# Feed-forward up-projection: the seven-product scheme starts one chunk earlier, with the first-pair schedule reordered on the scalar, vector and tensor engines

A Trainium2 kernel in raw Bass, reviewed for correctness before it was run.

## The reference

~~~python
import math
import jax, jax.numpy as jnp
from jax import lax
import numpy as np
D_MODEL = 1024
BATCH = 1
SEQ = 512
DEPTH = 4
N_MIXERS = 3
N_ATTN_LAYERS = (DEPTH + 2) // 3
N_CONV_LAYERS = (DEPTH + 1) // 3
N_POOL_LAYERS = DEPTH // 3
N_HEADS = 8
HEAD_DIM = D_MODEL // N_HEADS // 2
ROT_DIM = HEAD_DIM // 4
ROPE_THETA = 500000.0
Q_BLOCK = 128
LAMBDA_STD = 0.1
CONV_WIDTH = 31
POOL_WINDOWS = (2, 4, 8, 16)
N_POOL_GROUPS = len(POOL_WINDOWS)
POOL_GROUP = D_MODEL // N_POOL_GROUPS
D_FF = int(math.ceil(8 * D_MODEL / 3 / 256) * 256)
ALPHA = float((2 * DEPTH) ** 0.25)
BETA = float((8 * DEPTH) ** -0.25)
LN_EPS = 1e-5
kernel_name = 'hybrid_diffattn_conformer_pool_deepnorm'
def _layer_norm(x, g, b):
    x32 = x.astype(jnp.float32)
    mu = jnp.mean(x32, axis=-1, keepdims=True)
    var = jnp.mean(jnp.square(x32 - mu), axis=-1, keepdims=True)
    y = (x32 - mu) * lax.rsqrt(var + LN_EPS) * g.astype(jnp.float32) + b.astype(jnp.float32)
    return y.astype(x.dtype)
def _rms_norm(x, g):
    x32 = x.astype(jnp.float32)
    y = x32 * lax.rsqrt(jnp.mean(jnp.square(x32), axis=-1, keepdims=True) + LN_EPS) * g.astype(jnp.float32)
    return y.astype(x.dtype)
def _rope_tables(seq, dtype):
    inv_freq = ROPE_THETA ** (-jnp.arange(0, ROT_DIM, 2, dtype=jnp.float32) / ROT_DIM)
    pos = jnp.arange(seq, dtype=jnp.float32)
    ang = pos[:, None] * inv_freq[None, :]
    return jnp.cos(ang).astype(dtype), jnp.sin(ang).astype(dtype)
def _partial_rope(x, cos, sin):
    half = ROT_DIM // 2
    c = cos[None, :, None, None, :]
    s = sin[None, :, None, None, :]
    x1 = x[..., :half]
    x2 = x[..., half:ROT_DIM]
    return jnp.concatenate([x1 * c - x2 * s, x2 * c + x1 * s, x[..., ROT_DIM:]], axis=-1)
def _diff_attention(x, wqkv, wo, lam, subln_g, cos, sin, lambda_init):
    B, S, _ = x.shape
    qkv = x @ wqkv
    q, k, v = jnp.split(qkv, 3, axis=-1)
    q = _partial_rope(q.reshape(B, S, N_HEADS, 2, HEAD_DIM), cos, sin)
    k = _partial_rope(k.reshape(B, S, N_HEADS, 2, HEAD_DIM), cos, sin)
    v = v.reshape(B, S, N_HEADS, 2 * HEAD_DIM)
    lam32 = lam.astype(jnp.float32)
    lam_full = (jnp.exp(jnp.sum(lam32[0] * lam32[1])) - jnp.exp(jnp.sum(lam32[2] * lam32[3]))
                + lambda_init)
    scale = HEAD_DIM ** -0.5
    n_blocks = S // Q_BLOCK
    q_blocks = q.reshape(B, n_blocks, Q_BLOCK, N_HEADS, 2, HEAD_DIM).transpose(1, 0, 2, 3, 4, 5)
    starts = jnp.arange(n_blocks, dtype=jnp.int32) * Q_BLOCK
    k_pos = jnp.arange(S, dtype=jnp.int32)
    def one_block(args):
        q_blk, start = args
        s = jnp.einsum('bqhmd,bkhmd->bhmqk', q_blk, k).astype(jnp.float32) * scale
        q_pos = start + jnp.arange(Q_BLOCK, dtype=jnp.int32)
        causal = k_pos[None, :] <= q_pos[:, None]
        s = jnp.where(causal, s, -1e30)
        p = jax.nn.softmax(s, axis=-1)
        a = p[:, :, 0] - lam_full * p[:, :, 1]
        return jnp.einsum('bhqk,bkhe->bqhe', a.astype(v.dtype), v)
    o = lax.map(one_block, (q_blocks, starts))
    o = o.transpose(1, 0, 2, 3, 4).reshape(B, S, N_HEADS, 2 * HEAD_DIM)
    o = _rms_norm(o, subln_g) * (1.0 - lambda_init)
    return o.reshape(B, S, N_HEADS * 2 * HEAD_DIM) @ wo
def _conformer_conv(x, pw1_w, pw1_b, dw_w, dw_b, ln_g, ln_b, pw2_w, pw2_b):
    h = x @ pw1_w + pw1_b
    a, gate = jnp.split(h, 2, axis=-1)
    h = a * jax.nn.sigmoid(gate)
    h = lax.conv_general_dilated(
        h, dw_w[:, None, :].astype(h.dtype), window_strides=(1,),
        padding=[(CONV_WIDTH - 1, 0)],
        dimension_numbers=('NWC', 'WIO', 'NWC'),
        feature_group_count=D_MODEL) + dw_b
    h = jax.nn.silu(_layer_norm(h, ln_g, ln_b))
    return h @ pw2_w + pw2_b
def _multiscale_pool(x, pool_w, pool_b, pool_scale):
    B, S, D = x.shape
    x32 = x.astype(jnp.float32)
    csum = jnp.concatenate([jnp.zeros((B, 1, D), jnp.float32), jnp.cumsum(x32, axis=1)], axis=1)
    t_idx = jnp.arange(S, dtype=jnp.int32)
    outs = []
    for g, w in enumerate(POOL_WINDOWS):
        cg = csum[..., g * POOL_GROUP:(g + 1) * POOL_GROUP]
        upper = cg[:, 1:]
        lower = jnp.concatenate([jnp.zeros((B, w - 1, POOL_GROUP), jnp.float32),
                                 cg[:, :S - w + 1]], axis=1)
        count = jnp.minimum(t_idx + 1, w).astype(jnp.float32)[None, :, None]
        outs.append((upper - lower) / count)
    pooled = (jnp.concatenate(outs, axis=-1) - x32).astype(x.dtype)
    y = jnp.einsum('bsgc,gcd->bsgd', pooled.reshape(B, S, N_POOL_GROUPS, POOL_GROUP), pool_w)
    return (y.reshape(B, S, D) + pool_b) * pool_scale
def _swiglu(x, w13, w2):
    h = x @ w13
    g, u = jnp.split(h, 2, axis=-1)
    return (jax.nn.silu(g) * u) @ w2
def setup_inputs(seed: int = 0) -> dict:
    key = jax.random.key(seed)
    ks = jax.random.split(key, 24)
    D = D_MODEL
    f32 = jnp.float32
    nrm = lambda k, shape, s: jax.random.normal(k, shape, f32) * s
    return {
        'x': nrm(ks[0], (BATCH, SEQ, D), 1.0),
        'attn_wqkv': nrm(ks[1], (N_ATTN_LAYERS, D, 3 * D), D ** -0.5),
        'attn_wo': nrm(ks[2], (N_ATTN_LAYERS, D, D), BETA * D ** -0.5),
        'attn_lambda': nrm(ks[3], (N_ATTN_LAYERS, 4, HEAD_DIM), LAMBDA_STD),
        'attn_subln_g': 1.0 + nrm(ks[4], (N_ATTN_LAYERS, 2 * HEAD_DIM), 0.02),
        'conv_pw1_w': nrm(ks[5], (N_CONV_LAYERS, D, 2 * D), D ** -0.5),
        'conv_pw1_b': nrm(ks[6], (N_CONV_LAYERS, 2 * D), 0.02),
        'conv_dw_w': nrm(ks[7], (N_CONV_LAYERS, CONV_WIDTH, D), CONV_WIDTH ** -0.5),
        'conv_dw_b': nrm(ks[8], (N_CONV_LAYERS, D), 0.02),
        'conv_ln_g': 1.0 + nrm(ks[9], (N_CONV_LAYERS, D), 0.02),
        'conv_ln_b': nrm(ks[10], (N_CONV_LAYERS, D), 0.02),
        'conv_pw2_w': nrm(ks[11], (N_CONV_LAYERS, D, D), BETA * D ** -0.5),
        'conv_pw2_b': nrm(ks[12], (N_CONV_LAYERS, D), 0.02),
        'pool_w': nrm(ks[13], (N_POOL_LAYERS, N_POOL_GROUPS, POOL_GROUP, POOL_GROUP), BETA * POOL_GROUP ** -0.5),
        'pool_b': nrm(ks[14], (N_POOL_LAYERS, D), 0.02),
        'pool_scale': 1.0 + nrm(ks[15], (N_POOL_LAYERS, D), 0.1),
        'ffn_w13': nrm(ks[16], (DEPTH, D, 2 * D_FF), D ** -0.5),
        'ffn_w2': nrm(ks[17], (DEPTH, D_FF, D), BETA * D_FF ** -0.5),
        'ln1_g': 1.0 + nrm(ks[18], (DEPTH, D), 0.02),
        'ln1_b': nrm(ks[19], (DEPTH, D), 0.02),
        'ln2_g': 1.0 + nrm(ks[20], (DEPTH, D), 0.02),
        'ln2_b': nrm(ks[21], (DEPTH, D), 0.02),
    }
def reference(x, attn_wqkv, attn_wo, attn_lambda, attn_subln_g,
              conv_pw1_w, conv_pw1_b, conv_dw_w, conv_dw_b, conv_ln_g, conv_ln_b,
              conv_pw2_w, conv_pw2_b, pool_w, pool_b, pool_scale,
              ffn_w13, ffn_w2, ln1_g, ln1_b, ln2_g, ln2_b):
    cos, sin = _rope_tables(x.shape[1], x.dtype)
    for i in range(DEPTH):
        mixer, j = i % N_MIXERS, i // N_MIXERS
        if mixer == 0:
            lambda_init = 0.8 - 0.6 * math.exp(-0.3 * i)
            h = _diff_attention(x, attn_wqkv[j], attn_wo[j], attn_lambda[j], attn_subln_g[j],
                                cos, sin, lambda_init)
        elif mixer == 1:
            h = _conformer_conv(x, conv_pw1_w[j], conv_pw1_b[j], conv_dw_w[j], conv_dw_b[j],
                                conv_ln_g[j], conv_ln_b[j], conv_pw2_w[j], conv_pw2_b[j])
        else:
            h = _multiscale_pool(x, pool_w[j], pool_b[j], pool_scale[j])
        x = _layer_norm(ALPHA * x + h, ln1_g[i], ln1_b[i])
        x = _layer_norm(ALPHA * x + _swiglu(x, ffn_w13[i], ffn_w2[i]), ln2_g[i], ln2_b[i])
    return x
_drawn_inputs = setup_inputs
def setup_inputs(seed=0):
    import zlib
    import numpy as np
    out = dict(_drawn_inputs(seed))
    spreads = {}
    factors = {'attn_lambda': 5.94,
     'attn_subln_g': 22.256,
     'conv_pw1_b': 8.0,
     'conv_dw_b': 8.0,
     'conv_ln_g': 24.937,
     'conv_ln_b': 23.495,
     'conv_pw2_b': 4.548,
     'pool_b': 4.57,
     'pool_scale': 3.584}
    for name, (base, spread) in spreads.items():
        noise = np.random.default_rng([zlib.crc32(name.encode()), seed]).standard_normal(out[name].shape)
        drawn = base * np.exp(spread * noise) if base else spread * noise
        out[name] = __import__('jax').numpy.asarray(drawn.astype(out[name].dtype))
    for name, factor in factors.items():
        out[name] = (out[name] * factor).astype(out[name].dtype)
    return out
~~~

## The kernel before

This version passed the check below.

Parts that the change does not touch are left out, as marked.

~~~python
import math
from contextlib import ExitStack
import numpy as np
import concourse.bass as bass
from concourse import mybir
D, SEQ, DEPTH = 1024, 512, 4
P = 128
KD = D // P
TB = SEQ // P
BANK = 512
HEADS, HD = 8, 64
ROT = HD // 4
CONV_W = 31
PAD = CONV_W - 1
WINDOWS = (2, 4, 8, 16)
DFF = int(math.ceil(8 * D / 3 / 256) * 256)
FC = DFF // P
ALPHA = float((2 * DEPTH) ** 0.25)
EPS = 1e-5
RING = 4
LEAD = 2
TAIL = 4
ORDER = (2, 3, 0, 1)
UNIT = 8 * P
IN_ORDER = (0, 1, 2, 3)
CHAINS = KD // 2
SUB = 32
ROWS = P // SUB
BLOCKS = CONV_W * ROWS
PER_PAIR = -(-BLOCKS // (KD - 2))
SEVEN_FROM, SEVEN_TO = 3, FC
SEVENS = SEVEN_TO - SEVEN_FROM
HALF = SEQ // 2
MIXER = ("attention", "convolution", "pooling")
UNITS = {"attention": (("v", KD), ("qk", 2 * HEADS), ("wo", KD)),
         "convolution": (("pw1", 2 * KD), ("pw2", KD)),
         "pooling": ()}
def lambda_init(i):
    return 0.8 - 0.6 * math.exp(-0.3 * i)
def tap_starts(stream):
    return [CONV_W * n for n in range(len(range(stream, CHAINS, 2)) + 1)]
def turned_chunk(r, q):
    return CHAINS + (q - r) % ROWS
def order_of(n):
    around_pooling = n // 2 < DEPTH and (MIXER[n // 2 % 3] == "pooling" and n % 2 == 0
                                         or n % 2 == 1 and n // 2 + 1 < DEPTH and MIXER[(n // 2 + 1) % 3] == "pooling")
    return IN_ORDER if around_pooling else ORDER
def to_pooling(b):
    return b % 2 == 0 and 0 < b < 2 * DEPTH and MIXER[b // 2 % 3] == "pooling"
def turned_before(b):
    return sum(TB for k in range(b) if not to_pooling(k))
def first_units():
    at, n = {}, 0
    for i in range(DEPTH):
        for stage, count in UNITS[MIXER[i % 3]] + (("up", 2 * FC), ("down", FC)):
            at[i, stage] = n
            n += count
    return at, n
AHEAD = 2
AHEAD_STAGES = ("v", "pw1", "up")
def ahead_starts():
    at, _ = first_units()
    return sorted(n for (i, stage), n in at.items() if stage in AHEAD_STAGES and (stage, MIXER[i % 3]) != ("up", "pooling"))
def ahead_place(u):
    for n, start in enumerate(ahead_starts()):
        if start <= u < start + AHEAD:
            return n, u - start
    return None
def ring_number(u):
    at, _ = first_units()
    behind_sevens = sum(at[i, "down"] <= u for i in range(DEPTH))
    return u - AHEAD * sum(start <= u for start in ahead_starts()) + behind_sevens * (-2 * SEVENS % RING)
def slot_user_before(u):
    place = ahead_place(u)
    if place:
        return ahead_starts()[place[0] - 1] + place[1] if place[0] else None
    for before in range(u - RING, -1, -1):
        if not ahead_place(before) and ring_number(before) == ring_number(u) - RING:
            return before
    return u - RING if u >= RING else None
def form_order():
    order = []
    for p in range(SEVENS):
        if p == 0:
            order += [(p, f) for f in ("A11", "S2", "A12", "S1", "S3")]
        else:
            order += [(p, "A11"), (p - 1, "A22"), (p - 1, "S4"), (p, "A12"), (p, "S2"), (p, "S1"), (p, "S3")]
    return order + [(SEVENS - 1, "A22"), (SEVENS - 1, "S4")]
FORM_NUMBER = {f: n + 1 for n, f in enumerate(form_order())}
FORMS = len(FORM_NUMBER)
G_A1, G_S1, G_S23, G_A22, G_S4 = range(5)
FORM_GROUP = {"A11": G_A1, "A12": G_A1, "S1": G_S1, "S2": G_S23, "S3": G_S23, "A22": G_A22, "S4": G_S4}
FORM_PLACE = {"A11": (0, 0), "A12": (0, 1), "S2": (1, 0), "S3": (1, 1), "A22": (2, 0), "S4": (2, 1), "S1": (3, 0)}
T3, T1, T2, T4 = range(4)
LOW_PLACE = (1, 0, 2, 3)
def up_bank(i, stage):
    return 4 if order_of(2 * i + (stage == "up") - 1) == ORDER else 0
def first_half(b):
    return slice(2 * P, SEQ) if order_of(b - 1) == ORDER else slice(0, 2 * P)
def second_half(b):
    return slice(0, 2 * P) if order_of(b - 1) == ORDER else slice(2 * P, SEQ)
def column_layout():
    at, n = {}, 0
    for j in range((DEPTH + 2) // 3):
        at["subln_g", j] = n
        n += 1
    for j in range((DEPTH + 1) // 3):
        for name, count in (("pw1_b", 2 * KD), ("dw_b", KD), ("dw_w", CONV_W * KD), ("turned_b", ROWS)):
            at[name, j] = n
            n += count
    return at, n
C_IDENT, C_MASK, C_COS, C_SIN = 0, P, 2 * P, 2 * P + SEQ
C_ALL = C_SIN + SEQ
T_TURN, T_SMALL, T_ALL = 0, 2 * P, 2 * P + SUB
GROUPS = len(WINDOWS)
EDGE = max(WINDOWS)
B_FIRST, B_EDGE = GROUPS * P, 2 * GROUPS * P
B_ALL = B_EDGE + GROUPS * EDGE
def build(nc, x, wqkv, wo, lam, pw1, cln_g, cln_b, pw2, pw2_b, pool_w, pool_b, pool_s, w13, w2, g1, b1, g2, b2,
          columns, constants, bands, turns, out):
    f32, f32r, bf16 = mybir.dt.float32, mybir.dt.float32r, mybir.dt.bfloat16
    ALU, ACT, AX = mybir.AluOpType, mybir.ActivationFunctionType, mybir.AxisListType
# ... lines 123 to 125 left out
    def sb(name, shape, dt=f32):
        return ctx.enter_context(nc.sbuf_tensor(name, shape, dt))
    def sem(name):
        return ctx.enter_context(nc.semaphore(name))
# ... lines 130 to 132 left out
    diffT = sb("diffT", [P, 2, SEQ])
    f_hi = nc.alloc_sbuf_tensor_at("f_hi", [P, AHEAD, UNIT], f32r, offset=shared0)
    f_lo = nc.alloc_sbuf_tensor_at("f_lo", [P, AHEAD, UNIT], f32r, offset=shared0 + AHEAD * UNIT * 4)
    t_hi = nc.alloc_sbuf_tensor_at("t_hi", [P, 4, 4, HALF], f32r, offset=shared0)
    x_nat = sb("x_nat", [P, TB, D])
    xT_hi = sb("xT_hi", [P, KD, SEQ], f32r)
    xT_lo = sb("xT_lo", [P, KD, SEQ], f32r)
    hid = sb("hid", [P, FC * SEQ])
    raw = sb("raw", [P, RING, UNIT])
    shared3 = -(-nc.sbuf_base // 32) * 32
# ... lines 143 to 193 left out
    cln_g_rows, cln_b_rows = mix_gb[:, 0, :], hid[:, dw0 + KD * SEQ:dw0 + KD * SEQ + D]
    t_raw = hid[:, (FC - 8) * SEQ:FC * SEQ].rearrange("p (f k n) -> p f k n", f=4, k=4)
    turn_ident = lam_all.rearrange("p j n -> p (j n)")[:, 0:T_ALL]
    warm = sb("warm", [P, 1])
# ... lines 198 to 202 left out
    ps = ctx.enter_context(nc.psum_tensor("ps", [P, 8, BANK], f32))
    T_BANK, S_BANK = 3, 4
# ... lines 205 to 244 left out
    def gated_before(i, stage):
        n = 0
        for j in range(i):
            n += FC + (KD if MIXER[j % 3] == "convolution" else 0)
        return n + (KD if stage == "up" and MIXER[i % 3] == "convolution" else 0)
    def chunks_before(i, stage):
        n = 0
        for j in range(i + 1):
# ... lines 253 to 256 left out
            if j < i:
                n += FC
        return n
    def weight_hi(u):
# ... lines 261 to 267 left out
    def seven_units(i, p):
        return tuple(unit0[i, "up"] + 2 * (SEVEN_FROM + p) + h for h in range(2))
    def seven_slot(i, q):
        return ring_number(unit0[i, "up"] + 2 * SEVEN_TO + q) % RING
    def form(tiles, i, f):
        q, h = FORM_PLACE[f]
# ... lines 274 to 287 left out
    def _(sp):
# ... lines 289 to 317 left out
        def load_up(i):
            u0 = unit0[i, "up"]
            for c in range(FC):
                for h in range(2):
                    u = u0 + 2 * c + h
                    src = by_columns(w13[i], h * DFF + c * P)
                    if SEVEN_FROM <= c - 2 < SEVEN_TO:
                        p = SEVENS * i + c - 2 - SEVEN_FROM
                        sp.wait_ge(form_lo[G_S4], p + 1)
                        sp.wait_ge(form_lo[G_S1], p + 1)
                        sp.dma_start(raw[:, u % RING, :].rearrange("p (k n) -> p k n", n=P), src).then_inc(raw_loaded[u % RING], 16)
                    else:
                        load(u, src)
        def load_down(i):
            u0 = unit0[i, "down"]
            sp.wait_ge(form_lo[G_S4], SEVENS * (i + 1) - 1)
            sp.wait_ge(form_lo[G_S1], SEVENS * (i + 1) - 1)
            for c in range(2):
                sp.dma_start(raw[:, (u0 + c) % RING, :], by_rows(w2[i], c)).then_inc(raw_loaded[(u0 + c) % RING], 16)
            sp.wait_ge(form_lo[G_S4], SEVENS * (i + 1))
            sp.wait_ge(form_lo[G_S1], SEVENS * (i + 1))
            with sp.Fori(0, FC // RING) as it:
                for c in range(RING):
                    load(u0 + 2 + c, by_rows(w2[i], it * RING + (2 + c)), it)
# ... lines 342 to 355 left out
        for i in range(DEPTH):
            j = i // 3
            mixer = MIXER[i % 3]
            if mixer == "attention":
                for c in range(0 if i else RING, KD):
                    load_v(i, c)
                load_pairs(wqkv[j], unit0[i, "qk"], HEADS, 0, D)
                load_rows(wo[j], unit0[i, "wo"], KD)
            elif mixer == "convolution":
                load_pairs(pw1[j], unit0[i, "pw1"], KD, 0, D)
                load_rows(pw2[j], unit0[i, "pw2"], KD)
# ... lines 367 to 377 left out
    def _(pool):
# ... lines 379 to 386 left out
        for i in range(DEPTH):
            mixer = MIXER[i % 3]
            for half, (g, b) in enumerate(((g1, b1), (g2, b2))):
                n = 2 * i + half
# ... lines 391 to 394 left out
                if half == 1 and i + 1 < DEPTH and MIXER[(i + 1) % 3] == "convolution":
# ... lines 396 to 398 left out
                    pool.dma_start(turn_ident, turns).then_inc(turn_loaded, 16)
                if half == 0 and mixer == "attention":
                    with pool.Fori(0, HEADS) as h:
                        pool.wait_ge(o_ms_done, h + (heads + 1))
                        nc.gpsimd.tensor_tensor(o_rstd[:, :], o_ms[:, :], neg_half[:, :], ALU.pow).then_inc(o_rstd_done, 1)
                    heads += HEADS
                if half == 1:
                    pool.wait_ge(xT_hi_done, turned_before(n + 1))
                    pool.wait_ge(xT_lo_done, turned_before(n + 1))
                    for p in range(SEVENS):
# ... lines 409 to 414 left out
                        if m:
                            pool.wait_ge(form_lo[G_S23], m)
                        nc.gpsimd.tensor_tensor(s23[:, 0, :], low[:, 0:BANK], top[:, 0:BANK], ALU.subtract).then_inc(form_sum, 1)
                        pool.wait_ge(form_sum, 4 * m + 2)
                        nc.gpsimd.tensor_tensor(s23[:, 1, :], low[:, BANK:2 * BANK], s23[:, 0, :], ALU.subtract).then_inc(form_sum, 1)
                        pool.wait_ge(form_lo[G_A1], m + 1)
                        nc.gpsimd.tensor_tensor(top[:, BANK:2 * BANK], top[:, BANK:2 * BANK], s23[:, 0, :], ALU.subtract).then_inc(form_sum, 1)
                if to_pooling(n + 1):
# ... lines 423 to 441 left out
                    for k in range(2):
                        nc.gpsimd.tensor_tensor(pool_wt[:, k, :], pool_wt[:, k, :], mix_gb[:, 0, :], ALU.mult).then_inc(pool_scaled, 1)
                if half == 0 and mixer == "convolution":
                    pool.wait_ge(mix_loaded, 16)
                    pool.dma_start(cln_g_rows, cln_g[i // 3:i // 3 + 1, :].to_broadcast([P, D])).then_inc(mix_loaded, 16)
# ... lines 447 to 462 left out
    def _(act):
# ... lines 464 to 481 left out
        def up(i, stage, n, func, bias, beside=None):
            u0, g0, bank = unit0[i, stage], gated_before(i, stage), up_bank(i, stage)
            which = 0 if stage == "up" else 1
            last_done = (lambda: None)
            def pair(c, it=None):
                for k in range(1 if c == 0 else 0, 2):
                    split_w(u0 + 2 * c + LEAD + k, it)
# ... lines 489 to 494 left out
                kind = dict(bias=bias(c)) if bias else {}
                nc.scalar.activation(gate[:, c % 2, :], ps[:, bank + 2 * (c % 2) + which, :], func, **kind).then_inc(gate_done, 1)
            def activated(c):
                act.wait_ge(w_used, u0 + 2 * c + which + 1)
                if g0 + c >= 2:
                    act.wait_ge(gated, g0 + c - 1)
                nc.scalar.activation(gate[:, c % 2, :], ps[:, bank + 2 * (c % 2) + which, :], func).then_inc(gate_done, 1)
            def turned_hi(r):
                act.wait_ge(t_sum_done, 4 * i + r + 1)
                nc.scalar.activation(t_hi[:, (T3, T1, T2, T4)[r], :, :], t_raw[:, (T3, T1, T2, T4)[r], :, :], ACT.Copy).then_inc(t_hi_done, 1)
            def form_high(p, g):
                m, (ug, uu) = SEVENS * i + p, seven_units(i, p)
                top, low = raw[:, ug % RING, :], raw[:, uu % RING, :]
                if g == G_A1:
                    act.wait_ge(raw_loaded[ug % RING], loaded(ug))
                    free, src, to = "A12", top, w_hi[:, seven_slot(i, 0), :]
                elif g == G_S1:
                    act.wait_ge(form_sum, 4 * m + 1)
                    free, src, to = "S1", low[:, 0:BANK], form(w_hi, i, "S1")
                elif g == G_S23:
                    act.wait_ge(form_sum, 4 * m + 3)
                    free, src, to = "S3", s23[:, :, :].rearrange("p h n -> p (h n)"), w_hi[:, seven_slot(i, 1), :]
                elif g == G_A22:
                    act.wait_ge(raw_loaded[uu % RING], loaded(uu))
                    free, src, to = "A22", low[:, BANK:2 * BANK], form(w_hi, i, "A22")
                else:
                    act.wait_ge(form_sum, 4 * m + 4)
                    free, src, to = "S4", top[:, BANK:2 * BANK], form(w_hi, i, "S4")
                if p:
                    act.wait_ge(form_used, used(i, p - 1, free))
                else:
                    act.wait_ge(w_used, u0 + 2 * SEVEN_FROM - RING + {"A12": 1, "S3": 2, "A22": 3, "S4": 3, "S1": 4}[free])
                nc.scalar.activation(to, src, ACT.Copy).then_inc(form_hi[g], 1)
            def keep_first(p):
                act.wait_ge(form_used, used(i, p, "A11"))
                if p > 1:
                    act.wait_ge(c21_done, SEVENS * i + p - 1)
                nc.scalar.activation(sums_kept(i)[0][:, p % 2, :], ps[:, seven_bank(i), 0:HALF], ACT.Copy).then_inc(kept, 1)
            def first_tokens(p):
                c = SEVEN_FROM + p
                act.wait_ge(form_used, used(i, p, "A12"))
                act.wait_ge(gated, g0 + c - 1)
                nc.scalar.activation(gate[:, c % 2, 0:HALF], ps[:, seven_bank(i), 0:HALF], func).then_inc(head_done, 1)
            def last_tokens(p):
                c = SEVEN_FROM + p
                act.wait_ge(c12_done, SEVENS * i + p + 1)
                nc.scalar.activation(gate[:, c % 2, HALF:SEQ], gate[:, c % 2, HALF:SEQ], func).then_inc(gate_done, 1)
            if bias is None:
                for k in range(AHEAD + 1, 2 * SEVEN_FROM):
                    split_w(u0 + k)
                activated(0)
                activated(1)
                for r in range(4):
                    turned_hi(r)
                form_high(0, G_A1)
                form_high(0, G_S23)
                activated(SEVEN_FROM - 1)
                form_high(0, G_A22)
                form_high(0, G_S4)
                form_high(0, G_S1)
                keep_first(0)
                first_tokens(0)
                for p in range(1, SEVENS):
                    form_high(p, G_A1)
                    form_high(p, G_S1)
                    form_high(p, G_S23)
                    keep_first(p)
                    form_high(p, G_A22)
                    form_high(p, G_S4)
                    last_tokens(p - 1)
                    first_tokens(p)
                after, last = u0 + 2 * SEVEN_TO, SEVENS - 1
                act.wait_ge(form_used, used(i, last, "A12"))
                split_w(after)
                act.wait_ge(form_used, used(i, last, "S1"))
                act.wait_ge(gated, g0 + 1)
                split_a(hid[:, 0:SEQ], 0)
                act.wait_ge(form_used, used(i, last, "S3"))
                split_w(after + 1)
                act.wait_ge(gated, g0 + 2)
                split_a(hid[:, SEQ:2 * SEQ], 1)
                last_tokens(last)
                act.wait_ge(form_used, used(i, last, "S4"))
                act.wait_ge(gated, g0 + n)
            else:
                for c in range(n):
                    pair(c)
        def down(i, stage, n, base, arrived):
            u0 = unit0[i, stage]
# ... lines 584 to 603 left out
        def blocks(i, half):
# ... lines 605 to 614 left out
            if to_pooling(b):
                act.wait_ge(a_lo_done, chunks_before(i, "down") + FC)
            elif half or MIXER[i % 3] != "pooling":
                for k in range(AHEAD):
                    split_w(next_unit(i, half) + k)
            squares(0)
            for s in range(TB):
                if s < TB - 1:
                    squares(s + 1)
                if s == TB - 1 and to_pooling(b):
                    for k in range(AHEAD):
                        split_w(next_unit(i, half) + k)
                elif s == TB - 1:
                    split_w(next_unit(i, half) + AHEAD)
                transposed(b, s)
        transposed(0, 0)
        split_w(0)
        transposed(0, 1)
        for k in range(1, AHEAD + 1):
            split_w(k)
        transposed(0, 2)
        transposed(0, 3)
        heads = 0
        for i in range(DEPTH):
            mixer = MIXER[i % 3]
            if mixer == "attention":
                for c in range(1, KD):
                    split_w(unit0[i, "v"] + c + LEAD)
# ... lines 643 to 743 left out
                blocks(i, 0)
            elif mixer == "convolution":
                c0 = col["pw1_b", i // 3] + KD
                w_at, b_at = col["dw_w", i // 3] + CHAINS * CONV_W, col["turned_b", i // 3]
# ... lines 748 to 784 left out
    def _(dve):
# ... lines 786 to 922 left out
        for i in range(DEPTH):
            mixer = MIXER[i % 3]
            if mixer == "attention":
# ... lines 926 to 933 left out
                PER = 2 * (4 * 2 + 2)
# ... lines 935 to 1040 left out
            elif mixer == "convolution":
# ... lines 1042 to 1067 left out
                ALONE, PACE = 8, 6
# ... lines 1069 to 1131 left out
            u0, g0 = unit0[i, "up"], gated_before(i, "up")
            bank = up_bank(i, "up")
            def pair(c, it=None):
                for k in range(1 if c == 0 else 0, 2):
                    split_w(u0 + 2 * c + LEAD + k, it)
                dve.wait_ge(gate_done, (0 if it is None else it * 2) + (g0 + c + 1))
                dve.wait_ge(w_used, (0 if it is None else it * RING) + (u0 + 2 * c + 2))
                dst = hid[:, c * SEQ:(c + 1) * SEQ] if it is None else hid[:, bass.ds(it * (2 * SEQ) + c * SEQ, SEQ)]
                nc.vector.tensor_tensor(dst, gate[:, c % 2, :], ps[:, bank + 2 * (c % 2) + 1, :], ALU.mult).then_inc(gated, 1)
            def gating(c):
                dve.wait_ge(gate_done, g0 + c + 1)
                dve.wait_ge(w_used, u0 + 2 * c + 2)
                nc.vector.tensor_tensor(hid[:, c * SEQ:(c + 1) * SEQ], gate[:, c % 2, :], ps[:, bank + 2 * (c % 2) + 1, :], ALU.mult).then_inc(gated, 1)
            def tokens_whole():
                turns = turned_before(2 * i + 2)
                dve.wait_ge(xT_hi_done, turns)
                dve.wait_ge(xT_lo_done, turns)
                for r, (k0, at) in enumerate(((4, HALF), (0, HALF), (0, 0), (4, 0))):
                    nc.vector.tensor_tensor(t_raw[:, r, :, :], xT_hi[:, k0:k0 + 4, at:at + HALF].bitcast(f32),
                                            xT_lo[:, k0:k0 + 4, at:at + HALF].bitcast(f32), ALU.add).then_inc(t_raw_done, 1)
            def token_sums():
                r22, r12, r11, r21 = (t_raw[:, r, :, :] for r in range(4))
                dve.wait_ge(t_raw_done, 4 * i + 2)
# ... lines 1155 to 1161 left out
                nc.vector.tensor_tensor(r21, r21, r11, ALU.subtract).then_inc(t_sum_done, 1)
            def turned_lo(r):
                dve.wait_ge(t_hi_done, 4 * i + r + 1)
                nc.vector.tensor_tensor(t_lo[:, LOW_PLACE[r], :, :], t_raw[:, r, :, :], t_hi[:, r, :, :].bitcast(f32), ALU.subtract).then_inc(t_lo_done, 1)
            def form_low(p, g):
                m, (ug, uu) = SEVENS * i + p, seven_units(i, p)
                top, low = raw[:, ug % RING, :], raw[:, uu % RING, :]
                dve.wait_ge(form_hi[g], m + 1)
                if g == G_A1:
                    src, hi, to = top, w_hi[:, seven_slot(i, 0), :], w_lo[:, seven_slot(i, 0), :]
                elif g == G_S23:
                    src, hi, to = s23[:, :, :].rearrange("p h n -> p (h n)"), w_hi[:, seven_slot(i, 1), :], w_lo[:, seven_slot(i, 1), :]
                else:
                    f = {G_S1: "S1", G_A22: "A22", G_S4: "S4"}[g]
                    src = {G_S1: low[:, 0:BANK], G_A22: low[:, BANK:2 * BANK], G_S4: top[:, BANK:2 * BANK]}[g]
                    hi, to = form(w_hi, i, f), form(w_lo, i, f)
                nc.vector.tensor_tensor(to, src, hi.bitcast(f32), ALU.subtract).then_inc(form_lo[g], 1)
            X, Y, Z = seven_bank(i), seven_bank(i) + 1, seven_bank(i) + 2
            firsts, (u2, u3) = sums_kept(i)[0], (sums_kept(i)[1][:, h, :] for h in range(2))
            def make_u2(p):
                dve.wait_ge(kept, SEVENS * i + p + 1)
                dve.wait_ge(form_used, used(i, p, "S2"))
                nc.vector.tensor_tensor(u2, firsts[:, p % 2, :], ps[:, Y, 0:HALF], ALU.add).then_inc(u2_done, 1)
            def make_u3_c22(p):
                c = SEVEN_FROM + p
                dve.wait_ge(form_used, used(i, p, "S3"))
                nc.vector.tensor_tensor(u3, firsts[:, p % 2, :], ps[:, Y, 0:HALF], ALU.add).then_inc(u3_done, 1)
                dve.wait_ge(u3_done, SEVENS * i + p + 1)
                nc.vector.tensor_tensor(hid[:, c * SEQ + HALF:(c + 1) * SEQ], u3, ps[:, Z, 0:HALF], ALU.add).then_inc(c22_done, 1)
            def make_c21(p):
                c = SEVEN_FROM + p
                dve.wait_ge(form_used, used(i, p, "A22"))
                nc.vector.tensor_tensor(hid[:, c * SEQ:c * SEQ + HALF], firsts[:, p % 2, :], ps[:, Y, 0:HALF], ALU.add).then_inc(c21_done, 1)
            def make_c12(p):
                c = SEVEN_FROM + p
                dve.wait_ge(form_used, used(i, p, "S4"))
                dve.wait_ge(u2_done, SEVENS * i + p + 1)
                nc.vector.tensor_tensor(gate[:, c % 2, HALF:SEQ], u2, ps[:, Z, 0:HALF], ALU.add).then_inc(c12_done, 1)
            def gating_seven(p):
                c = SEVEN_FROM + p
                dve.wait_ge(gate_done, g0 + c + 1)
                dve.wait_ge(c21_done, SEVENS * i + p + 1)
                dve.wait_ge(c22_done, SEVENS * i + p + 1)
                both = hid[:, c * SEQ:(c + 1) * SEQ]
                nc.vector.tensor_tensor(both, gate[:, c % 2, :], both, ALU.mult).then_inc(gated, 1)
            split_w(u0 + AHEAD + 1)
            if mixer == "pooling":
                tokens_whole()
            for k in range(AHEAD + 2, 2 * SEVEN_FROM - 1):
                split_w(u0 + k)
            if mixer != "pooling":
                tokens_whole()
            gating(0)
            token_sums()
            split_w(u0 + 2 * SEVEN_FROM - 1)
            for r in range(4):
                turned_lo(r)
            form_low(0, G_A1)
            gating(SEVEN_FROM - 2)
            form_low(0, G_S23)
            form_low(0, G_A22)
            form_low(0, G_S4)
            gating(SEVEN_FROM - 1)
            form_low(0, G_S1)
            make_u2(0)
            for p in range(1, SEVENS):
                form_low(p, G_A1)
                make_u3_c22(p - 1)
                form_low(p, G_S1)
                form_low(p, G_S23)
                make_c21(p - 1)
                form_low(p, G_A22)
                make_c12(p - 1)
                form_low(p, G_S4)
                gating_seven(p - 1)
                make_u2(p)
            after, last = u0 + 2 * SEVEN_TO, SEVENS - 1
            split_w(after)
            split_a(hid[:, 0:SEQ], 0, chunks_before(i, "down") + 1)
            make_u3_c22(last)
            split_w(after + 1)
            if to_pooling(2 * i + 2):
                dve.wait_ge(form_lo[G_S23], SEVENS * (i + 1))
                nc.vector.memset(zeros[:, :], 0.0).then_inc(zeroed, 1)
            make_c21(last)
            split_a(hid[:, SEQ:2 * SEQ], 1, chunks_before(i, "down") + 2)
            make_c12(last)
            gating_seven(last)
            down(i, "down", FC, 0)
            blocks(i, 1, unit0[i, "down"] + FC - 1)
    @block.tensor
    def _(pe):
# ... lines 1254 to 1257 left out
        def split_ready(u, it=None):
            step = 0 if it is None else it * RING
            pe.wait_ge(w_hi_done, step + (u + 1))
            pe.wait_ge(w_lo_done, step + (u + 1))
        def up_unit(u, bank, it=None, part=None):
            if not part:
                split_ready(u, it)
            ks = range(KD) if part is None else range(part * KD // 4, (part + 1) * KD // 4)
            for k in ks:
                w = [x[:, k * P:(k + 1) * P] for x in (weight_hi(u), weight_lo(u))]
                m = exact(ps[:, bank, :], w, (xT_hi[:, k, :], xT_lo[:, k, :]), k == 0, k == KD - 1)
            if part in (None, 3):
                m.then_inc(w_used, 1)
        def up_columns(u, bank, at):
            split_ready(u)
            for k in range(KD):
                w = [x[:, k * P:(k + 1) * P] for x in (weight_hi(u), weight_lo(u))]
                m = exact(ps[:, bank, at], w, (xT_hi[:, k, at], xT_lo[:, k, at]), k == 0, k == KD - 1)
            return m
        def up(i, stage, n, first_down=None):
            u0, g0, bank = unit0[i, stage], gated_before(i, stage), up_bank(i, stage)
            b = 2 * i + (stage == "up")
            def pair(c, it=None):
                if g0 + c >= 2:
                    pe.wait_ge(gated, (0 if it is None else it * 2) + (g0 + c - 1))
                for s in range(2):
                    up_unit(u0 + 2 * c + s, bank + 2 * (c % 2) + s, it)
            turned(b)
            for k in range(AHEAD + 1):
                up_columns(u0 + k, bank + k, second_half(b)).then_inc(w_used, 1)
            up_unit(u0 + AHEAD + 1, bank + AHEAD + 1)
            X, Y, Z = seven_bank(i), seven_bank(i) + 1, seven_bank(i) + 2
            def tokens(f, k):
                if f in ("A11", "A12", "S4"):
                    k0, at = {"A11": (0, 0), "A12": (4, 0), "S4": (4, HALF)}[f]
                    return xT_hi[:, k0 + k, at:at + HALF], xT_lo[:, k0 + k, at:at + HALF]
                r = {"A22": T4, "S1": T1, "S2": T2, "S3": T3}[f]
                return t_hi[:, r, k, :], t_lo[:, LOW_PLACE[r], k, :]
            def product(p, f):
                m, g = SEVENS * i + p, FORM_GROUP[f]
                pe.wait_ge(form_hi[g], m + 1)
                pe.wait_ge(form_lo[g], m + 1)
                if f == "A11" and p:
                    pe.wait_ge(head_done, m)
                elif f == "A12":
                    pe.wait_ge(kept, m + 1)
                elif f == "S2":
                    pe.wait_ge(t_lo_done, 4 * (i + 1))
                    if p:
                        pe.wait_ge(c21_done, m)
                elif f == "S1" and p:
                    pe.wait_ge(c12_done, m)
                elif f == "S3":
                    pe.wait_ge(u2_done, m + 1)
                elif f == "A22":
                    pe.wait_ge(u3_done, m + 1)
                elif f == "S4":
                    pe.wait_ge(c22_done, m + 1)
                dst = ps[:, {"A11": X, "A12": X, "S1": Z, "S4": Z}.get(f, Y), 0:HALF]
                hi, lo = form(w_hi, i, f), form(w_lo, i, f)
                for k in range(4):
                    at = slice(k * P, (k + 1) * P)
                    x_hi, x_lo = tokens(f, k)
                    ms = [nc.tensor.matmul(dst, hi[:, at], x_hi, start=k == 0 and f in ("A11", "S1", "S2"), stop=False, skip_group_check=True),
                          nc.tensor.matmul(dst, hi[:, at], x_lo, start=False, stop=False, skip_group_check=True),
                          nc.tensor.matmul(dst, lo[:, at], x_hi, start=False, stop=k == 3, skip_group_check=True)]
                    if k == 0 and (p, f) == (SEVENS - 1, "A11"):
                        for m, done in zip(ms, (w_hi_done, w_lo_done, w_used)):
                            m.then_inc(done, 2 * SEVENS)
                ms[-1].then_inc(form_used, 1)
            if stage == "up":
                for c in range(2, SEVEN_FROM):
                    pair(c)
                order = form_order()
                for p, f in order[:-2]:
                    product(p, f)
                first_down(0)
                for p, f in order[-2:]:
                    product(p, f)
                first_down(1)
            else:
                for c in range(2, n):
                    pair(c)
        def down_block(acts, u, t, start, stop, half=None):
            lhs = [a[:, t * P:(t + 1) * P] for a in acts]
            for h in range(2):
                m = exact(ps[:, 2 * t + h, :], lhs, [w[:, h * BANK:(h + 1) * BANK] for w in (weight_hi(u), weight_lo(u))], start, stop)
            return m
        def chunk_ready(n, it=None):
            step = 0 if it is None else it * RING
            pe.wait_ge(a_hi_done, step + n)
            pe.wait_ge(a_lo_done, step + n)
        def turn(b, s):
            t = order_of(b - 1)[s]
            if b:
                pe.wait_ge(x_new, TB * (b - 1) + s + 1)
            else:
                pe.wait_ge(x_loaded[t], 16)
            for k in range(KD):
                m = nc.tensor.transpose(ps[:, 2 * t + k // 4, (k % 4) * P:(k % 4 + 1) * P], x_nat[:, t, k * P:(k + 1) * P], ident)
            m.then_inc(xT_ready, 1)
        def pool_turn(b, t):
            pe.wait_ge(x_new, TB * (b - 1) + t + 1)
            for h in range(2):
                for k in range(4):
                    c = 4 * h + k
# ... lines 1364 to 1429 left out
        def down_end(i, stage, n):
# ... lines 1431 to 1462 left out
            if b < 2 * DEPTH and not to_pooling(b):
                turns_end(b)
        def idle_products(n, bank=3):
            for _ in range(n):
                nc.tensor.matmul(ps[:, bank, :], zeros[:, 0:P], zeros[:, 0:BANK], start=True, stop=True)
        pe.wait_ge(zeroed, 1)
        idle_products(8)
# ... lines 1470 to 1475 left out
        for i in range(DEPTH):
            mixer = MIXER[i % 3]
            if mixer == "attention":
                u0, H0 = unit0[i, "qk"], heads
                v0 = unit0[i, "v"]
                turned(2 * i)
                for c in range(AHEAD + 1):
                    for t in order_of(2 * i - 1)[2:]:
                        m = v_block(v0, c, t)
                    m.then_inc(w_used, 1)
                for c in range(AHEAD + 1, KD):
                    split_ready(v0 + c)
                    for t in range(TB):
# ... lines 1489 to 1495 left out
                def unit(r, it=None, part=None):
                    if r >= 2 and not part:
                        pe.wait_ge(rope_taken, at(it, 2, 2 * H0 + r - 1))
                    up_unit(u0 + r, r % 2, it, part)
                def scores(j, c, it):
                    k = TB * (H0 + j) + c
# ... lines 1502 to 1510 left out
                    for m in range(2):
                        rows = slice(m * HD, (m + 1) * HD)
                        bank = S_BANK + 2 * (c % 2) + m
                        for h in range(2):
                            outs, q0 = slice(h * HD, (h + 1) * HD), c * P + h * HD
                            nc.tensor.matmul(ps[outs, bank, 0:w], qkT[rows, j % 2, 0, q0:q0 + HD], qkT[rows, j % 2, 1, 0:w],
                                             start=True, stop=False, tile_position=(m * HD, h * HD))
                    for m in range(2):
                        bank = S_BANK + 2 * (c % 2) + m
                        e = nc.tensor.matmul(ps[:, bank, c * P:w], ident_b[:, :], mask_b[:, :], start=False, stop=True)
                    e.then_inc(s_ready, 1)
                def turn_diff(j, c, it):
# ... lines 1523 to 1773 left out
def turned_identities():
    return np.concatenate([np.tile(np.eye(P), 2), np.tile(np.eye(SUB), (ROWS, 1))], axis=1).astype(np.float32)
# ... lines 1776 to 1784 left out
def kernel(**inputs):
# ... lines 1786 to 1815 left out
    for name, v in send.items():
        arrays[f"in_{name}"] = np.ascontiguousarray(v)
        aps[name] = nc.dram_tensor(f"in_{name}", v.shape, mybir.dt.from_np(v.dtype), kind="ExternalInput").ap()
    out = nc.dram_tensor("out", (SEQ, D), mybir.dt.float32, kind="ExternalOutput").ap()
# ... lines 1820 to 1823 left out
~~~

## The change

The up-projection computes most of its 22 gate/up chunk pairs with seven half-size products instead of eight. This version moves the switch from chunk 3 to chunk 2, so 20 pairs per layer use the cheaper form. The first pair's A11 product now runs before unit `u0 + 3`, so the scalar engine can copy A11 out while the tensor engine works on that unit. Splits, token sums and gatings on the scalar and vector engines are reordered to feed this.

~~~diff
--- before.py
+++ after.py
@@ -27,9 +27,9 @@
 SUB = 32
 ROWS = P // SUB
 BLOCKS = CONV_W * ROWS
 PER_PAIR = -(-BLOCKS // (KD - 2))
-SEVEN_FROM, SEVEN_TO = 3, FC
+SEVEN_FROM, SEVEN_TO = 2, FC
 SEVENS = SEVEN_TO - SEVEN_FROM
 HALF = SEQ // 2
 MIXER = ("attention", "convolution", "pooling")
 UNITS = {"attention": (("v", KD), ("qk", 2 * HEADS), ("wo", KD)),
@@ -81,9 +81,9 @@
 def form_order():
     order = []
     for p in range(SEVENS):
         if p == 0:
-            order += [(p, f) for f in ("A11", "S2", "A12", "S1", "S3")]
+            order += [(p, f) for f in ("A11", "A12", "S2", "S1", "S3")]
         else:
             order += [(p, "A11"), (p - 1, "A22"), (p - 1, "S4"), (p, "A12"), (p, "S2"), (p, "S1"), (p, "S3")]
     return order + [(SEVENS - 1, "A22"), (SEVENS - 1, "S4")]
 FORM_NUMBER = {f: n + 1 for n, f in enumerate(form_order())}
@@ -539,21 +539,19 @@
                 c = SEVEN_FROM + p
                 act.wait_ge(c12_done, SEVENS * i + p + 1)
                 nc.scalar.activation(gate[:, c % 2, HALF:SEQ], gate[:, c % 2, HALF:SEQ], func).then_inc(gate_done, 1)
             if bias is None:
-                for k in range(AHEAD + 1, 2 * SEVEN_FROM):
-                    split_w(u0 + k)
+                split_w(u0 + AHEAD + 1)
+                form_high(0, G_A1)
                 activated(0)
-                activated(1)
+                keep_first(0)
+                form_high(0, G_S23)
                 for r in range(4):
                     turned_hi(r)
-                form_high(0, G_A1)
-                form_high(0, G_S23)
-                activated(SEVEN_FROM - 1)
+                activated(1)
+                form_high(0, G_S1)
                 form_high(0, G_A22)
                 form_high(0, G_S4)
-                form_high(0, G_S1)
-                keep_first(0)
                 first_tokens(0)
                 for p in range(1, SEVENS):
                     form_high(p, G_A1)
                     form_high(p, G_S1)
@@ -1204,26 +1202,20 @@
                 dve.wait_ge(c22_done, SEVENS * i + p + 1)
                 both = hid[:, c * SEQ:(c + 1) * SEQ]
                 nc.vector.tensor_tensor(both, gate[:, c % 2, :], both, ALU.mult).then_inc(gated, 1)
             split_w(u0 + AHEAD + 1)
-            if mixer == "pooling":
-                tokens_whole()
-            for k in range(AHEAD + 2, 2 * SEVEN_FROM - 1):
-                split_w(u0 + k)
-            if mixer != "pooling":
-                tokens_whole()
+            tokens_whole()
+            form_low(0, G_A1)
+            token_sums()
+            form_low(0, G_S23)
             gating(0)
-            token_sums()
-            split_w(u0 + 2 * SEVEN_FROM - 1)
-            for r in range(4):
+            for r in range(3):
                 turned_lo(r)
-            form_low(0, G_A1)
-            gating(SEVEN_FROM - 2)
-            form_low(0, G_S23)
+            form_low(0, G_S1)
+            gating(1)
+            turned_lo(3)
             form_low(0, G_A22)
             form_low(0, G_S4)
-            gating(SEVEN_FROM - 1)
-            form_low(0, G_S1)
             make_u2(0)
             for p in range(1, SEVENS):
                 form_low(p, G_A1)
                 make_u3_c22(p - 1)
@@ -1284,9 +1276,8 @@
                     up_unit(u0 + 2 * c + s, bank + 2 * (c % 2) + s, it)
             turned(b)
             for k in range(AHEAD + 1):
                 up_columns(u0 + k, bank + k, second_half(b)).then_inc(w_used, 1)
-            up_unit(u0 + AHEAD + 1, bank + AHEAD + 1)
             X, Y, Z = seven_bank(i), seven_bank(i) + 1, seven_bank(i) + 2
             def tokens(f, k):
                 if f in ("A11", "A12", "S4"):
                     k0, at = {"A11": (0, 0), "A12": (4, 0), "S4": (4, HALF)}[f]
@@ -1325,18 +1316,19 @@
                         for m, done in zip(ms, (w_hi_done, w_lo_done, w_used)):
                             m.then_inc(done, 2 * SEVENS)
                 ms[-1].then_inc(form_used, 1)
             if stage == "up":
-                for c in range(2, SEVEN_FROM):
-                    pair(c)
                 order = form_order()
-                for p, f in order[:-2]:
+                product(*order[0])
+                up_unit(u0 + AHEAD + 1, bank + AHEAD + 1)
+                for p, f in order[1:-2]:
                     product(p, f)
                 first_down(0)
                 for p, f in order[-2:]:
                     product(p, f)
                 first_down(1)
             else:
+                up_unit(u0 + AHEAD + 1, bank + AHEAD + 1)
                 for c in range(2, n):
                     pair(c)
         def down_block(acts, u, t, start, stop, half=None):
             lhs = [a[:, t * P:(t + 1) * P] for a in acts]
~~~

## The check

The check is the build for the chip, then a run in the instruction-level simulator with its race detector on. The run must end, and the outputs must be finite and agree with the reference within bounds. The ways it can end:

A. it passes
B. a data race: two accesses to the same memory (SBUF, PSUM or DRAM) that nothing orders, a PSUM bank conflict among them
C. a semaphore race: a wait that different increments can meet, or an increment or clear that is not ordered with a wait and can change what the wait sees
D. deadlock or hang: instructions wait on each other for ever, whether the build finds the cycle, the simulator stops, or the run times out
E. NaN or inf turns up in an output or on the way
F. wrong values: finite, but they differ from the reference by more than the check allows
G. a read of memory that was never written or still holds another tile's data, or an access out of bounds
H. the build refuses the kernel: no space, an operand or instruction that the hardware rules do not allow, or a check of the builder such as low-precision accumulation
I. the chip stops the program with an error

## The review, before the run

**Slot arithmetic.** FC = 22, so SEVENS goes from 19 to 20, and `-2 * SEVENS % RING` goes from 2 to 0. Let R be the ring number of unit u0+2. Then `seven_slot(i, 0)` is R+42, which is slot R+2. The forms lie as follows:
- A11/A12 in R+2 (units u0-2, or u0 in the pooling layer)
- S2/S3 in R+3
- A22/S4 in R, the slot of unit u0+2
- S1 in R+1, the slot of unit u0+3

The first-pair waits `u0 + 2 * SEVEN_FROM - RING + {...}` become u0+1, u0+2, u0+3 and u0+4. Each covers the last user of its slot. Safe.

**Counts.** Four ordinary units plus `then_inc(done, 2 * SEVENS)` give 4+40 = 44. `gate_done` and `gated` get 2+20 = 22 per layer. `form_used` gets 140 per layer, and `FORM_NUMBER` follows the new order. Safe.

**Raw ring.** Chunks 2 and 3 go through `load`. Chunk 4 waits for S4 and S1 of pair 0. `load_down` waits for pair 18, which is chunk 20. Safe.

**Deadlock.** A11 needs only the A1 forms, and `form_low(0, G_A1)` needs only turned tokens and `form_high`. Unit 3 needs its split. A12 needs `kept`. S2 needs all four `t_lo_done`; `turned_lo(3)` sits behind `gating(1)`, which needs unit 3, and that was issued earlier. S3 needs `u2_done`. No cycle.

**t_hi over f_hi/f_lo.** Both start at `shared0` and fill 16 KB. `turned_hi` now follows `keep_first(0)`, whose wait on A11 implies that units u0 to u0+2 are finished. Safe.

**PSUM.** X, Y and Z appear to be in the four banks that chunks 0 and 1 do not use; `seven_bank` is not shown. A12 still accumulates on A11 in X, with unit 3 in another bank. `start` on A11, S1 and S2 still opens each group. Gate halves are reused only behind `gated >= g0 + 1`.

**Least trusted: where `keep_first(0)` writes.** The destination is `sums_kept(i)[0]`, whose definition is also not shown. Four facts point to its home:
- It depends on the layer, as `form` and `seven_slot` do.
- It is a pair of tiles, each [P, 2, HALF] = 512 fp32.
- `FORM_PLACE` leaves exactly one hole, (3, 1): 512 words in `w_hi` and 512 in `w_lo`.
- The old scalar order put `keep_first(0)` straight after `form_high(0, G_S1)`, which waits for the last unit in that slot.

So `firsts` very probably lies in `w_hi[:, seven_slot(i, 3), BANK:]`, and u2/u3 in the same half of `w_lo`.

Under the new numbering that slot holds unit u0+3. The tensor engine runs `product(*order[0])` and then `up_unit(u0 + AHEAD + 1, bank + AHEAD + 1)`. The scalar engine runs `keep_first(0)` after only `act.wait_ge(form_used, used(i, p, "A11"))`. For p = 0 nothing makes it wait for `w_used >= u0 + 4`; that wait comes later, in `form_high(0, G_S1)`.

The copy of A11 therefore writes 256 columns of `w_hi` for unit 3, at BANK to BANK+HALF. Those are the stationary blocks k = 4 and 5, which the tensor engine reads at the same time. Nothing orders the write and the reads. Had the detector been off, the up half of chunk 1 would be wrong.

The u2 write is safe: `make_u2(0)` follows `gating(1)`, which waits for `w_used >= u0 + 4`.

If the sums have memory of their own, every other suspicion above closes and the version passes.

**Numerics.** One more chunk in the seven-product form adds a little rounding to hi/lo-split products. This is harmless.

Chances: A 24%, B 61%, C 2%, D 3%, E 1%, F 6%, G 1%, H 1%, I 1%.

Forecast: B.

## The result

The version failed with a data race.

~~~text
RaceCondition: Single-core race (core 0)
WRITE(over_hi_52) without proper synchronization with prior op READ(w_hi) which is PE instruction #1404, but this WRITE is only synchronized with PE instructions through #1391.
Prior Instruction I-11753 :  PE Matmult out=[dt.float32@ps_set+3584:[[4096, 128], [1, 512]]] in=[dt.float32r@xT_hi_set+2048:[[4096, 128], [1, 512]], dt.float32r@w_hi_set+3584:[[4096, 128], [1, 128]]] start_tensor_calc=False stop_tensor_calc=False tile_size=(128, 128) tile_position=(0, 0) 
Current Instruction I-2650 : ACT Activation wait:S[form_used]>=1 out=[dt.float32@over_hi_52_set+3584:[[4096, 128], [1, 256]]] in=[dt.float32@ps_set:[[4096, 128], [1, 256]], 0, 1, 0] func=ActivationFunctionType.Copy  update:S[kept]++1
~~~

## The repair

A later version passed the same check. Against the failing version:

~~~diff
--- before.py
+++ after.py
@@ -521,18 +521,20 @@
                     act.wait_ge(form_sum, 4 * m + 4)
                     free, src, to = "S4", top[:, BANK:2 * BANK], form(w_hi, i, "S4")
                 if p:
                     act.wait_ge(form_used, used(i, p - 1, free))
                 else:
                     act.wait_ge(w_used, u0 + 2 * SEVEN_FROM - RING + {"A12": 1, "S3": 2, "A22": 3, "S4": 3, "S1": 4}[free])
                 nc.scalar.activation(to, src, ACT.Copy).then_inc(form_hi[g], 1)
             def keep_first(p):
                 act.wait_ge(form_used, used(i, p, "A11"))
+                if p == 0:
+                    act.wait_ge(w_used, u0 + 2 * SEVEN_FROM)
                 if p > 1:
                     act.wait_ge(c21_done, SEVENS * i + p - 1)
                 nc.scalar.activation(sums_kept(i)[0][:, p % 2, :], ps[:, seven_bank(i), 0:HALF], ACT.Copy).then_inc(kept, 1)
             def first_tokens(p):
                 c = SEVEN_FROM + p
                 act.wait_ge(form_used, used(i, p, "A12"))
                 act.wait_ge(gated, g0 + c - 1)
                 nc.scalar.activation(gate[:, c % 2, 0:HALF], ps[:, seven_bank(i), 0:HALF], func).then_inc(head_done, 1)
             def last_tokens(p):
@@ -1287,26 +1289,27 @@
             def product(p, f):
                 m, g = SEVENS * i + p, FORM_GROUP[f]
                 pe.wait_ge(form_hi[g], m + 1)
                 pe.wait_ge(form_lo[g], m + 1)
                 if f == "A11" and p:
                     pe.wait_ge(head_done, m)
                 elif f == "A12":
                     pe.wait_ge(kept, m + 1)
                 elif f == "S2":
-                    pe.wait_ge(t_lo_done, 4 * (i + 1))
+                    pe.wait_ge(t_lo_done, 4 * i + 3)
                     if p:
                         pe.wait_ge(c21_done, m)
                 elif f == "S1" and p:
                     pe.wait_ge(c12_done, m)
                 elif f == "S3":
                     pe.wait_ge(u2_done, m + 1)
                 elif f == "A22":
+                    pe.wait_ge(t_lo_done, 4 * (i + 1))
                     pe.wait_ge(u3_done, m + 1)
                 elif f == "S4":
                     pe.wait_ge(c22_done, m + 1)
                 dst = ps[:, {"A11": X, "A12": X, "S1": Z, "S4": Z}.get(f, Y), 0:HALF]
                 hi, lo = form(w_hi, i, f), form(w_lo, i, f)
                 for k in range(4):
                     at = slice(k * P, (k + 1) * P)
                     x_hi, x_lo = tokens(f, k)
                     ms = [nc.tensor.matmul(dst, hi[:, at], x_hi, start=k == 0 and f in ("A11", "S1", "S2"), stop=False, skip_group_check=True),
~~~

## Which parts matter

Each of these was run through the same check:

- only the part of the repair at lines 530 to 530 (from `if p > 1:`) of the failing version: passed the check
- only the part of the repair at lines 1296 to 1296 (from `pe.wait_ge(t_lo_done, 4 * (i + 1))`) of the failing version: failed with a data race, as before
- only the part of the repair at lines 1304 to 1304 (from `pe.wait_ge(u3_done, m + 1)`) of the failing version: failed with a data race, as before

## Why

The fault is an SBUF overlap between the kept A11 sums and the weights of unit `u0 + 3`.

The tool names both accesses. The write is an ACT copy of 256 columns to `over_hi_52_set+3584`. It waits for `S[form_used]>=1` and increments `kept`, so it is `keep_first(0)` in layer 0: A11 of pair 0 is number 1 in `FORM_NUMBER`. The read is a PE matmul whose stationary operand is `w_hi_set+3584`.

**The address.** A partition row of `w_hi` is 4096 words, four slots of `UNIT` = 1024. Word 3584 is 3·1024 + 512, which is slot 3 at block k = 4. The moving operand `xT_hi_set+2048` is also k = 4 (4·512), and the output `ps_set+3584` is bank 7. With `up_bank` 4 in layer 0, that is `up_unit(u0 + AHEAD + 1, bank + AHEAD + 1)`. Its slot agrees: u0 = 8 + 16 + 8 = 32, and `ring_number(35)` = 35 − 2·2 = 31, which is 3 modulo 4. `sums_kept(0)[0]` therefore starts in the second half of the slot that holds unit `u0 + 3`. The 256 words written cover its blocks k = 4 and 5.

**The order.** On the tensor engine, the changed code issues `product(*order[0])` (A11), then unit `u0 + 3`, then A12. On the scalar engine `keep_first(0)` waits only for A11 through `act.wait_ge(form_used, used(i, p, "A11"))`. Before it, `activated(0)` waits for `w_used` only up to `u0 + 1`. Nothing holds the copy back until unit `u0 + 3` has read its weights.

The tool's numbers fit. If PE instruction 1391 is A11's last matmul and each block takes three matmuls, blocks 0 to 3 are 1392 to 1403 and the first matmul of block 4 is 1404, the one named.

**Why it was safe before.** The earlier version had two orderings, and the change removed both. On PE every ordinary unit ran before A11, so the wait for A11 covered them. On ACT `keep_first(0)` followed `form_high(0, G_S1)`, whose wait comes to `u0 + 2 * SEVEN_FROM`.

**The repair.** The line that cures the fault is `act.wait_ge(w_used, u0 + 2 * SEVEN_FROM)` under `if p == 0:`. With `SEVEN_FROM` = 2 the target is `u0 + 4`, the count after `m.then_inc(w_used, 1)` on the last matmul of unit `u0 + 3`. That part alone passed the check. It is a real ordering and not a silencer, because the increment sits on the matmul that ends the reads. It adds no cycle: unit `u0 + 3` precedes A12, the tensor engine's first wait for `kept`, and the unit's own splits stand before `keep_first(0)` on the scalar engine and before any wait for `kept` on the vector engine. Its price is that the A11 copy no longer overlaps unit `u0 + 3`.

The two `t_lo_done` lines have nothing to do with the race. They let S2 start after three turned token blocks and move the fourth to A22, which uses T4. Each alone failed with a data race, as before.

**Not settled.** The tool stopped at the first race, in layer 0. If `sums_kept` has the same place in `seven_slot(i, 3)` in every layer, the slot arithmetic gives the same overlap in later layers, but its definition is not printed and no run shows it. The place of u2 and u3 in `w_lo` is not shown by the message. Putting `keep_first(0)` back after `form_high(0, G_S1)` would restore the old ACT ordering; not run.

## On a chip

It can do harm on a chip: the engines run in parallel and are ordered only by semaphores, so A11 partial sums could replace weights that the tensor engine has yet to read, and chunk 1's up half would then come out wrong; nothing shown says that the chip would report it. This rests on the Trainium skill's "Trainium Architecture — The Big Picture" page, which calls unsynchronised concurrent access to the same memory a real hazard, and on the code. Whether a given run goes wrong depends on timing, and no chip run is shown.

## The review in hindsight

The review forecast B and named the right place: `keep_first(0)` writing over `w_hi` of unit `u0 + 3` while the tensor engine reads it.

The step that decided it was to look for the home of `sums_kept` without its definition. It used the one hole in `FORM_PLACE`, at (3, 1), and the place that the old scalar order gave to `keep_first(0)`. It then asked which unit owns that slot under the new numbering, and whether any scalar wait before the copy covers that unit. The tool's offsets confirm the columns it gave, "BANK to BANK+HALF", and "blocks k = 4 and 5".

One sentence claims too much: "Had the detector been off, the up half of chunk 1 would be wrong." The race makes that possible. Whether the copy lands before the reads depends on timing, and no run shows the values.

## What to carry to other kernels

When work on one engine is moved ahead of other work, list every wait on the moved instruction's semaphore and ask what else it used to imply through program order. Here the wait for A11 had also covered the last ordinary weight unit, and the move took that away. Scratch placed in the part of a ring slot that a new layout leaves unused must be ordered behind the slot's last reader; check this above all on the first trip, when an ordinary user still holds the whole slot. Reordering two engines in one change can remove both orderings that protected the same bytes.
